# A change to a kernel

A Trainium2 kernel in raw Bass. Each change is traced through the code before it is run; then its result is given, and at the end why.

## The inputs

From the reference program:

~~~python
D_MODEL = 1024
BATCH = 1
SEQ = 256
DEPTH = 2
PLE_DIM = 256
NSA_HEADS = 8
NSA_HEAD_DIM = 64
NSA_GROUPS = 2
NSA_Q_PER_GROUP = NSA_HEADS // NSA_GROUPS
CMP_BLOCK = 32
CMP_STRIDE = 16
CMP_HIDDEN = 4 * NSA_HEAD_DIM
SLC_BLOCK = 64
N_SELECT = 16
WINDOW = 512
Q_BLOCK = 128
RET_HEADS = 4
RET_HEAD_DIM = 128
RET_CHUNK = 128
ROPE_BASE = 10000.0
D_FF = 4 * D_MODEL
EPS = 1e-6
MASK_VALUE = -1e30
FORCE_SCORE = 1e4
NSA_Q_W = NSA_HEADS * NSA_HEAD_DIM
NSA_KV_W = NSA_GROUPS * NSA_HEAD_DIM
NSA_GATE_W = 3 * NSA_HEADS
RET_W = RET_HEADS * RET_HEAD_DIM
IN_SPLITS = (NSA_Q_W, NSA_KV_W, NSA_KV_W, NSA_KV_W, NSA_KV_W, NSA_KV_W, NSA_KV_W, NSA_GATE_W,
             RET_W, RET_W, RET_W, RET_W, D_MODEL, D_MODEL)
D_IN = sum(IN_SPLITS)
HEAD_DIM = 64
MIX_WIDTH = D_MODEL
SB_WIDTH = MIX_WIDTH // 2
SB_HEADS = SB_WIDTH // HEAD_DIM
SSM_WIDTH = MIX_WIDTH - SB_WIDTH
SSM_GROUP = 16
SSM_GROUPS = SSM_WIDTH // SSM_GROUP
SSM_STATE = 64
DSA_HEADS = MIX_WIDTH // HEAD_DIM
def setup_inputs(seed=0):
    out = dict(first_inputs(seed))
    for name, value in second_inputs(seed + 1).items():
        if name != "x":
            out[name + "_2"] = value
    return out
def setup_inputs(seed=0):
    import zlib
    import numpy as np
    out = dict(_drawn_inputs(seed))
    spreads = {}
    factors = {'nsa_q_norm': 3.943,
     'nsa_k_norm': 3.636,
     'cmp_pos_k': 6.391,
     'cmp_pos_v': 2.844,
     'norm_ple': 3.099,
     'ssm_log_dt_2': 45.424,
     'ssm_lam_re_2': 64.0,
     'ssm_lam_im_2': 41.56,
     'ssm_b_re_2': 58.056,
     'ssm_b_im_2': 51.784,
     'ssm_c_re_2': 50.904,
     'ssm_c_im_2': 56.312,
     'ssm_b_glu_2': 53.031}
    for name, (base, spread) in spreads.items():
        noise = np.random.default_rng([zlib.crc32(name.encode()), seed]).standard_normal(out[name].shape)
        drawn = base * np.exp(spread * noise) if base else spread * noise
        out[name] = __import__('jax').numpy.asarray(drawn.astype(out[name].dtype))
    for name, factor in factors.items():
        out[name] = (out[name] * factor).astype(out[name].dtype)
    return out
~~~

## The kernel

This version passes the check below. Parts that the changes do not touch are left out, as marked.

~~~python
from contextlib import ExitStack
import numpy as np
import concourse.bass as bass
from concourse import mybir
F32 = mybir.dt.float32
F32R = mybir.dt.float32r
ALU = mybir.AluOpType
ACT = mybir.ActivationFunctionType
AX_X = mybir.AxisListType.X
P = 128
S = 256
TT = S // P
D = 1024
KT = D // P
DEPTH = 2
DFF = 4 * D
FB = DFF // P
BANK = 512
SLOT = 4096
RING = 3
EPS = 1e-6
MASKED = -1e30
HEADS, DH, GROUPS = 8, 64, 2
NCMP, CMP_STRIDE, CMP_LEN, CMP_HID = 16, 16, 32, 256
Z_Q, Z_KC, Z_VC, Z_KS, Z_VS, Z_KW, Z_VW, Z_GATE = 0, 512, 640, 768, 896, 1024, 1152, 1280
Z_RQ, Z_RK, Z_RV, Z_RG, Z_MA, Z_MB, D_IN = 1304, 1816, 2328, 2840, 3352, 4376, 5400
# ... lines 27 to 29 left out
ALPHA = (2 * DEPTH) ** 0.25
# ... lines 31 to 46 left out
CONST_AT = {}
# ... lines 48 to 56 left out
        lo, hi = CONST_AT[name]
# ... lines 58 to 71 left out
    far = np.exp(lg[None, :, None] * (diff[:, None] + P))
# ... lines 73 to 96 left out
def _mlp_tiles(pre):
# ... lines 98 to 100 left out
    return order + [f"{pre}ff2.7"]
TILES = [f"in{c}" for c in range(N_IN)] + ["up_nsa", "up_ret", "out0", "out1"] + _mlp_tiles("")
TILES += ["gate0", "gate1"]
assert len(TILES) % RING == 0
HID_SLOTS = 2
def _mlp_names(pre, n, kind):
# ... lines 107 to 117 stand in the diff
TILES2 += _mlp_tiles("B.")
SPLITS = [f"in{c}" for c in range(N_IN)] + ["out0", "out1"] + _mlp_tiles("") + ["gate0", "gate1"]
SPLITS2 = ["sbo0", "sbo1"] + _mlp_tiles("A.") + ["dso0", "dso1"] + _mlp_tiles("B.")
def _places(splits):
# ... lines 122 to 128 stand in the diff
    places.update((name, first[name]) for name in splits if name in first)
    return places
PLACES, PLACES2 = _places(SPLITS), _places(SPLITS2)
def split_halves(name):
    return KT * (D_IN - (N_IN - 1) * BANK) // 2 if name == f"in{N_IN - 1}" else SLOT // 2
POOL_SPLITS = [f"in{c}" for c in range(N_IN)] + ["out0", "out1", "sbo0", "sbo1", "dso0", "dso1"]
class Signal:
    def __init__(self, sem, per_layer, start=0):
        self.sem, self.per_layer, self.start = sem, per_layer, start
# ... lines 138 to 144 left out
class Steps:
    def __init__(self, where):
        self.where, self.count, self.last = where, {}, None
    def up(self, signal, by=1):
        self.count[signal] = self.count.get(signal, 0) + by
        self.last = signal
        return signal.sem
    def at(self, signal, n):
        return self.where.value(signal, n)
    def reached(self):
        return self.at(self.last, self.last.start + self.count[self.last])
    def check(self):
        bad = {s.sem.name: (n, s.per_layer) for s, n in self.count.items() if n != s.per_layer}
        assert not bad, bad
class Line:
    def __init__(self, banks, names, ready, saved):
        self.banks, self.names, self.ready, self.saved, self.at = banks, names, ready, saved, 0
    def next(self, name):
        assert self.names[self.at] == name, (self.names[self.at], name)
        self.at += 1
        return self.banks[(self.at - 1) % 2], self.at
    def nth_save(self, name):
        return self.names.index(name) + 3
    def again(self, names):
# ... lines 169 to 179 stand in the diff
    shape[axis] = n
    return ap.broadcast_to(shape)
# ... lines 182 to 184 left out
def program(nc, ctx, I, out):
# ... lines 186 to 191 left out
    def sig(name, per_layer=0, start=0):
        return Signal(ctx.enter_context(nc.semaphore(name)), per_layer, start)
    ring = [sb(f"ring{i}", [P, SLOT]) for i in range(RING)]
    x = sb("x", [P, TT, D])
    hT = sb("hT", [P, KT, S])
    big = sb("big", [P, TT * D_IN])
    scr = sb("scr", [P, 2304])
    rows = sb("rows", [P, 2048])
    tmp = sb("tmp", [P, 2048])
    const = sb("const", [P, CONST_W])
    work = sb("work", [P, 10848])
    tiny = sb("tiny", [P, 512])
    p_sb = sb("p_sb", [P, TT, PLE])
    pT = sb("pT", [P, 2, S])
    psum = ctx.enter_context(nc.psum_tensor("psum", [P, 8 * BANK], F32))
    bank = [psum[:, b * BANK:(b + 1) * BANK] for b in range(8)]
    scores = psum[:, 4 * BANK:8 * BANK]
    K = {name: const[:, lo:hi] for name, (lo, hi) in CONST_AT.items()}
# ... lines 210 to 220 left out
    ht_hi, ht_lo = wide_digits("ht_hi"), wide_digits("ht_lo")
    HALF = SLOT // 2
# ... lines 223 to 229 stand in the diff
    def part(lo, width, pattern=None, **sizes):
        ap = work[:, lo:lo + width]
        return ap.rearrange(pattern, **sizes) if pattern else ap
# ... lines 233 to 245 left out
    for kind, j0, nj, place in W1_PARTS:
# ... lines 247 to 262 left out
    ptb = scr[:, 0:2048].rearrange("p (b t) -> p b t", t=P)
# ... lines 264 to 267 left out
    mx, sums, wts = tiny[:, 120:136], tiny[:, 136:152], tiny[:, 152:168]
# ... lines 269 to 281 left out
    act_step, dve_step, pool_step = sig("act_step", 62), sig("dve_step", 51), sig("pool_step", 23)
# ... lines 283 to 309 left out
    BATCHES = [(0, 0, 4), (1, 0, 2), (1, 2, 2)]
    def batch_heads(b):
        _, h0, nh = BATCHES[b]
        return [4 * g + h for g in range(GROUPS) for h in range(h0, h0 + nh)]
    def batch_view(b):
        keys = (BATCHES[b][0] + 1) * P
# ... lines 316 to 322 left out
    def pe_kit(pe, st, wide_, aux_, tiles, splits, places):
        tile = {"at": 0, "owed": 0}
        def mm(o, lhsT, rhs, start, stop, signal=None):
            ins = pe.matmul(o, lhsT, rhs, start=start, stop=stop)
            if signal:
                ins.then_inc(st.up(signal), 1)
            elif tile["owed"]:
                ins.then_inc(st.up(tile_used, tile["owed"]), tile["owed"])
                tile["owed"] = 0
        def tp(o, in_, n=P, signal=None):
            ins = pe.transpose(o, in_, ident[0:n, 0:n])
            if signal:
                ins.then_inc(st.up(signal), 1)
            elif tile["owed"]:
                ins.then_inc(st.up(tile_used, tile["owed"]), tile["owed"])
                tile["owed"] = 0
        def next_tile(name, k, m):
            n = tile["at"]
            assert tiles[n] == name
            pe.wait_ge(tile_in[n % RING].sem, st.at(tile_in[n % RING], 16 * (n // RING + 1)))
            tile["at"] += 1
            return w_tile(n, (k, m))
        def tile_done():
            tile["owed"] += 1
        def turn_rows(names, source, ready=None, counts=(0, 0)):
            for n, name in enumerate(names):
                t, half = divmod(n, 2)
                if ready and half == 0:
                    pe.wait_ge(ready.sem, st.at(ready, counts[t]))
                b, nth = aux_.next(name)
                pe.wait_ge(aux_.saved.sem, st.at(aux_.saved, nth))
                for k in range(4):
                    lo = (4 * half + k) * P
                    tp(b[:, k * P:(k + 1) * P], source[:, t, lo:lo + P],
                       signal=aux_.ready if k == 3 else None)
# ... lines 358 to 363 left out
        def project(fills, names, between, saved=None, counts=(0, 0)):
# ... lines 365 to 392 left out
        def units_by_tile(line, names, w, col=0):
            for n, name in enumerate(names):
                b, nth = line.next(name)
                pe.wait_ge(line.saved.sem, st.at(line.saved, nth))
                for u in range(2):
                    lo = col + (2 * n + u) * P
                    for k in range(KT):
                        mm(b[:, u * S:(u + 1) * S], w[:, k, lo:lo + P], hT[:, k, :], k == 0, k == KT - 1,
                           line.ready if u == 1 and k == KT - 1 else None)
        def wait_split(name, half):
            signal, n = lower_digits(name, splits)
            pe.wait_ge(signal.sem, st.at(signal, 2 * n + half + 1))
        def next_split(name, k, m):
            next_tile(name, k, m)
            halves = [w_hi[place][:, 0:k * m // 2].rearrange("p (k n) -> p k n", k=k // 2) for place in places[name]]
            lo = w_lo[(tile["at"] - 1) % RING][:, 0:k * m].rearrange("p (k n) -> p k n", k=k)
            return lo, lambda kk, cols_: halves[kk // (k // 2)][:, kk % (k // 2), cols_]
        def products(o, a_hi, a_lo, b_hi, b_lo, start, stop, signal):
            mm(o, a_lo, b_hi, start, False)
            mm(o, a_hi, b_lo, False, False)
            mm(o, a_hi, b_hi, False, stop, signal)
# ... lines 414 to 430 left out
        def mlp(pre, turns, between=None):
# ... lines 432 to 467 left out
            def ff2(n):
                lo, hi = next_split(f"{pre}ff2.{n}", 4, D)
                wait_split(f"{pre}ff2.{n}", 1)
                pe.wait_ge(hid_lo_ready.sem, st.at(hid_lo_ready, FB // 2 * mlp_nth(pre) + 2 * n + 2))
                for q in range(4):
                    t, c = divmod(q, 2)
                    for k in range(4):
# ... lines 475 to 477 left out
                        tok, col = slice(t * P, (t + 1) * P), slice(c * BANK, (c + 1) * BANK)
# ... lines 479 to 482 left out
                tile_done()
# ... lines 484 to 487 left out
            ff2(7)
# ... lines 489 to 495 stand in the diff
        mm, tp, next_tile, tile_done = kit.mm, kit.tp, kit.next_tile, kit.tile_done
        turn_rows, rows_by_tile = kit.turn_rows, kit.rows_by_tile
        def chunk(c, between=None):
            kit.rows_by_split(wide_, [f"c{c}t{t}" for t in range(TT)], f"in{c}", ht_split, (2, 4),
                              min(BANK, D_IN - c * BANK), between)
        def score_batch(b):
            t, h0, nh = BATCHES[b]
            view, keys = batch_view(b)
# ... lines 504 to 511 left out
        def turn_probs(b):
            pe.wait_ge(probs_ready.sem, st.at(probs_ready, b + 1))
            for n in range(4):
                bk, nth = aux_.next(f"pt{b}.{n}")
                pe.wait_ge(aux_.saved.sem, st.at(aux_.saved, nth))
                for k in range(4):
                    lo = (4 * n + k) * P
                    tp(bk[:, k * P:(k + 1) * P], rows[:, lo:lo + P], signal=aux_.ready if k == 3 else None)
        def weigh_values(b, o, last_signal):
# ... lines 521 to 542 left out
        b, nth = aux_.next("cols")
# ... lines 544 to 569 left out
        b, nth = aux_.next("hid")
# ... lines 571 to 591 left out
        b, nth = aux_.next("kcT")
# ... lines 593 to 606 left out
        b, nth = aux_.next("pcT")
# ... lines 608 to 612 left out
        o, nth = wide_.next("o0")
# ... lines 614 to 618 left out
        o, nth = wide_.next("o1")
# ... lines 620 to 650 left out
        b, nth = aux_.next("pT")
# ... lines 652 to 690 left out
        def turn(t):
            for half in range(2):
                kit.turn_token(t, half, aux_.saved, aux_.nth_save(f"out{2 * t + half}"))
# ... lines 694 to 703 left out
    def act_rsqrt(st, act, dst, src, scale, eps, signal=None, power=-0.5):
        act.activation(dst, src, ACT.Ln, bias=eps_col[eps], scale=scale).then_inc(st.up(act_step), 1)
        act.wait_ge(st.last.sem, st.reached())
        act.activation(dst, dst, ACT.Exp, scale=power).then_inc(st.up(signal or act_step), 1)
# ... lines 708 to 711 left out
    def act_norm(st, act, signal=None, power=-0.5, squares=gate_t):
        for t in range(TT):
            act.activation(squares[:, t, :], x[:, t, :], ACT.Square, accum_out=nss[:, t:t + 1]).then_inc(st.up(act_step), 1)
        act.wait_ge(st.last.sem, st.reached())
        act_rsqrt(st, act, nrr, nss, 1.0 / D, EPS, signal, power)
    def act_split(st, act, tiles, splits, name, halves=(0, 1)):
        n = tiles.index(name)
        act.wait_ge(tile_in[n % RING].sem, st.at(tile_in[n % RING], 16 * (n // RING + 1)))
        places, width = PLACES if splits is SPLITS else PLACES2, split_halves(name)
        for h in halves:
# ... lines 722 to 728 stand in the diff
                .then_inc(st.up(w_hi_ready), 1)
    def lower_digits(name, splits):
        mine = [n for n in splits if (n in POOL_SPLITS) == (name in POOL_SPLITS)]
        return (w_lo_pool if name in POOL_SPLITS else w_lo_ready), mine.index(name)
    def lower_split(st, eng, tiles, splits, name):
        for h in range(2):
            lower_half(st, eng, tiles, splits, name, h)
    def lower_half(st, eng, tiles, splits, name, h):
        n, nth = tiles.index(name), splits.index(name)
        signal, _ = lower_digits(name, splits)
# ... lines 739 to 743 left out
    def hidden_pairs(name):
        kind, _, num = name.rpartition(".")
# ... lines 746 to 770 left out
        wide_, aux_ = wide.again(WIDE), aux.again(AUX)
# ... lines 772 to 799 left out
        hid, nth = aux_.banks[aux_.names.index("hid") % 2], aux_.names.index("hid") + 1
# ... lines 801 to 812 left out
        kv, nth = aux_.banks[aux_.names.index("w2") % 2], aux_.names.index("w2") + 1
# ... lines 814 to 829 left out
        b, nth = wide_.next("o0")
# ... lines 831 to 837 left out
        b, nth = wide_.next("o1")
# ... lines 839 to 883 left out
        wide_, aux_ = wide.again(WIDE), aux.again(AUX)
        def tt(o, a, b, op):
            return dve.tensor_tensor(o, a, b, op)
        def tsc(o, a, s1, op0, s2=None, op1=None):
            return dve.tensor_scalar(o, a, s1, s2, op0, op1) if op1 else dve.tensor_scalar(o, a, s1, None, op0)
        def copy(o, a):
            return dve.tensor_copy(o, a)
# ... lines 891 to 923 left out
        def save_probs(b):
            for n in range(4):
                bk, nth = aux_.next(f"pt{b}.{n}")
                dve.wait_ge(aux_.ready.sem, st.at(aux_.ready, nth))
                copy(scr[:, n * BANK:(n + 1) * BANK], bk).then_inc(st.up(aux_.saved), 1)
        b, nth = aux_.next("cols")
# ... lines 930 to 933 left out
        b, nth = aux_.next("zc")
# ... lines 935 to 961 left out
        for n, (col, r0, nh) in enumerate(((Z_KS, 12, 2), (Z_KW, 16, 2))):
# ... lines 963 to 973 left out
        b, nth = aux_.next("k")
        dve.wait_ge(aux_.ready.sem, st.at(aux_.ready, nth))
        tsc(kT.rearrange("p k t -> p (k t)"), b, cols[:, C_K:C_K + 1], ALU.mult).then_inc(st.up(aux_.saved), 1)
        b, nth = aux_.next("hid")
# ... lines 978 to 986 left out
        b, nth = aux_.next("w2")
        dve.wait_ge(kc_ready.sem, st.at(kc_ready, 1))
        tt(vz, bc(b[:, DH:2 * DH], 1, 4), bc(K["own_rows"], 2, DH), ALU.mult).then_inc(st.up(aux_.saved), 1)
        b, nth = aux_.next("kcT")
# ... lines 991 to 1025 left out
        b, nth = aux_.next("pcT")
# ... lines 1027 to 1046 left out
        b, nth = aux_.next("pT")
# ... lines 1048 to 1207 left out
    lrr = tiny[:, 350:352]
    lmv = tiny[:, 352:356].rearrange("p (t n) -> p t n", t=TT)
    lbn = tiny[:, 356:380].rearrange("p (t n) -> p t n", t=TT)
    dqT = part(0, 2048, "p (b t) -> p b t", t=S)
    dkT = part(2048, 1024, "p (v t) -> p v t", t=S)
    dv = part(3072, 512, "p (t n) -> p t n", t=TT)
# ... lines 1214 to 1220 stand in the diff
    (P_LR, P_LI, P_Y, P_TH, P_W, P_E, P_KQ, P_RED, P_HA, P_SN, P_CS, P_SIN, P_CM1, P_COS, P_MAG, P_NR, P_T1,
# ... lines 1222 to 1231 left out
    y_placed_dve, y_placed_act, y_ready = sig("y_placed_dve"), sig("y_placed_act"), sig("y_ready")
# ... lines 1233 to 1247 stand in the diff
        return [(dst[32 * jl:32 * jl + 32, :, :, w], src[32 * w:32 * w + 32, :, jl, :]) for w in range(CH) for jl in range(4)]
# ... lines 1249 to 1301 left out
    def pe_tail(pe, st):
        wide_, aux_ = wide.again(WIDE2), aux.again(AUX2)
        kit = pe_kit(pe, st, wide_, aux_, TILES2, SPLITS2, PLACES2)
        mm, tp, next_tile, tile_done = kit.mm, kit.tp, kit.next_tile, kit.tile_done
# ... lines 1306 to 1375 left out
        b, nth = wide_.next("kk")
# ... lines 1377 to 1401 left out
        b, nth = wide_.next("sv1")
# ... lines 1403 to 1421 left out
        for half in range(2):
# ... lines 1423 to 1442 left out
        def project_and_mlp(pre, name, norm):
            kit.project([f"{pre}out{n}" for n in range(4)], [f"{name}0", f"{name}1"], lambda: turn(norm, 0))
            turn(norm, 1)
            kit.mlp(pre, 4 * (norm > 1), lambda: turn(norm + 1, 0) if norm == 1 else None)
        def turn(norm, t):
            for half in range(2):
                kit.turn_token(t, half, ln_done, 4 * (norm - 1) + 2 * t + half + 1)
# ... lines 1450 to 1453 left out
        kit.units_by_tile(wide_, ["qi"], w)
        b, nth = wide_.next("kiw")
# ... lines 1456 to 1463 left out
        def index_scores(t):
            if t == 0:
                pe.wait_ge(wide_.saved.sem, st.at(wide_.saved, wide_.nth_save("kiw")))
            else:
                pe.wait_ge(idx_relu.sem, st.at(idx_relu, 1))
            keys = (t + 1) * P
# ... lines 1470 to 1475 left out
        kit.units_by_tile(wide_, ["dk"], w)
        b, nth = wide_.next("dv")
        pe.wait_ge(wide_.saved.sem, st.at(wide_.saved, nth))
        for t in range(TT):
            for k in range(KT):
                mm(b[:, t * S:(t + 1) * S], hT[:, k, t * P:(t + 1) * P], w[:, k, S:2 * S], k == 0, k == KT - 1,
# ... lines 1482 to 1541 stand in the diff
        def save(name, dst, lo=0, hi=BANK, scale=1.0, rows_=slice(0, P), last=True):
            b, nth = wide_.next(name)
            act.wait_ge(wide_.ready.sem, st.at(wide_.ready, nth))
            act.activation(dst, b[rows_, lo:hi], ACT.Copy, scale=scale) \
                .then_inc(st.up(wide_.saved if last else act_step), 1)
            return b
# ... lines 1548 to 1550 left out
        def high(norm, t):
            for half in range(2):
                n = 2 * t + half
                act.wait_ge(turned.sem, st.at(turned, 4 * (norm - 1) + n + 1))
# ... lines 1555 to 1558 left out
        act.activation(R[P_DT], R[P_DT], ACT.Exp).then_inc(st.up(dt_ready), 1)
# ... lines 1560 to 1563 left out
        def place(dst, src, signal):
# ... lines 1565 to 1586 left out
        b, nth = wide_.next("kk")
# ... lines 1588 to 1590 left out
        for w, lo, to, n in shifts:
# ... lines 1592 to 1672 left out
        b, nth = wide_.next("kiw")
        act.wait_ge(wide_.ready.sem, st.at(wide_.ready, nth))
        act.wait_ge(kiz_zero.sem, st.at(kiz_zero, 1))
        for hl in range(4):
            act.activation(kiz[32 * hl:32 * hl + 32, hl, :], b[0:32, 0:S], ACT.Copy).then_inc(st.up(act_step), 1)
        act.activation(wi, b[:, S:S + 16], ACT.Copy, scale=IDX_DIM ** -0.5 * IDX_HEADS ** -0.5) \
            .then_inc(st.up(wide_.saved), 1)
        def index_relu(t):
            act.wait_ge(idx_ready.sem, st.at(idx_ready, t + 1))
            if t:
                act.wait_ge(idx_summed.sem, st.at(idx_summed, 1))
            n = IDX_HEADS * (t + 1) * P
            act.activation(relu_[:, 0:n], scores[:, 0:n], ACT.Relu).then_inc(st.up(idx_relu), 1)
        index_relu(0)
        b, nth = wide_.next("dk")
        act.wait_ge(wide_.ready.sem, st.at(wide_.ready, nth))
        for f in range(2):
            src = b[64 * f:64 * f + 64, :].rearrange("p (u t) -> p u t", t=S)
            for r in range(2):
                act.activation(dkT[64 * r:64 * r + 64].rearrange("p (u f) t -> p f u t", f=2)[:, f], src, ACT.Copy) \
# ... lines 1693 to 1718 stand in the diff
            high(3, t)
        act_mlp(st, act, wide_, "B.", TILES2, SPLITS2)
        for t in range(TT):
            ln_deviation(4, t)
    def dve_tail(dve, st):
        wide_, aux_ = wide.again(WIDE2), aux.again(AUX2)
        def tt(o, a, b, op):
            return dve.tensor_tensor(o, a, b, op)
        def tsc(o, a, s1, op0, s2=None, op1=None):
            return dve.tensor_scalar(o, a, s1, s2, op0, op1) if op1 else dve.tensor_scalar(o, a, s1, None, op0)
        def stt(o, a, s1, b, op0, op1):
            return dve.scalar_tensor_tensor(out=o, in0=a, scalar=s1, in1=b, op0=op0, op1=op1)
        def copy(o, a):
            return dve.tensor_copy(o, a)
# ... lines 1733 to 1739 left out
        def split_turned(names):
            for n, name in enumerate(names):
                t, half = divmod(n, 2)
                b, nth = aux_.next(name)
                dve.wait_ge(aux_.ready.sem, st.at(aux_.ready, nth))
                hi, lo = (v[:, 4 * half:4 * half + 4, t * P:(t + 1) * P] for v in (ht_hi, ht_lo))
                b4 = b.rearrange("p (k t) -> p k t", t=P)
                copy(hi, b4).then_inc(st.up(dve_step), 1)
                dve.wait_ge(st.last.sem, st.reached())
                tt(lo, b4, hi.bitcast(F32), ALU.subtract).then_inc(st.up(aux_.saved), 1)
        def add_projected(pre, t, c):
            b, nth = aux_.next(f"{pre}out{2 * t + c}")
            dve.wait_ge(aux_.ready.sem, st.at(aux_.ready, nth))
            xv = x[:, t, c * BANK:(c + 1) * BANK]
            stt(xv, xv, ALPHA, b, ALU.mult, ALU.add).then_inc(st.up(aux_.saved), 1)
# ... lines 1755 to 1759 left out
        def layer_norm(n, add, between=None, turned_first=None):
            dve.wait_ge(ln_in.sem, st.at(ln_in, 32 * n))
            for t in range(TT):
# ... lines 1763 to 1780 left out
                if t == 0 and between:
                    between()
        def low(norm, n):
            t, half = divmod(n, 2)
            hi, lo = (v[:, 4 * half:4 * half + 4, t * P:(t + 1) * P] for v in (ht_hi, ht_lo))
# ... lines 1786 to 1798 stand in the diff
        save_turned([f"A.x{n}" for n in range(4)])
# ... lines 1800 to 1823 left out
        for _ in range(8):
# ... lines 1825 to 1973 left out
        def y_out(half):
# ... lines 1975 to 1979 left out
            for dst, src in y_pieces(half)[8:16]:
                copy(dst, src).then_inc(st.up(y_placed_dve), 1)
# ... lines 1982 to 1986 left out
        for t in range(TT):
            b, nth = aux_.next(f"ao{t}")
            dve.wait_ge(aux_.ready.sem, st.at(aux_.ready, nth))
            hi, lo = (v[:, 0:4, t * P:(t + 1) * P] for v in (ht_hi, ht_lo))
            b4 = b.rearrange("p (k t) -> p k t", t=P)
            copy(hi, b4).then_inc(st.up(dve_step), 1)
            dve.wait_ge(st.last.sem, st.reached())
            tt(lo, b4, hi.bitcast(F32), ALU.subtract).then_inc(st.up(aux_.saved), 1)
        dve.wait_ge(wide_.saved.sem, st.at(wide_.saved, wide_.nth_save("glu1")))
        tt(y1, y1, ge, ALU.mult).then_inc(st.up(dve_step), 1)
        dve.wait_ge(st.last.sem, st.reached())
# ... lines 1998 to 2004 stand in the diff
            save_x(1)
        def save_x(n):
            t, half = divmod(n, 2)
            dve.wait_ge(turned.sem, st.at(turned, 4 + n + 1))
            copy(hT[:, 4 * half:4 * half + 4, t * P:(t + 1) * P],
                 scores[:, n * BANK:(n + 1) * BANK].rearrange("p (k t) -> p k t", t=P)).then_inc(st.up(x_turned), 1)
# ... lines 2011 to 2014 left out
        def top_keys(t):
            keys = (t + 1) * P
# ... lines 2017 to 2021 left out
            for h in range(1, IDX_HEADS):
                dve.wait_ge(st.last.sem, st.reached())
                stt(s, rl[:, h, :], wi[:, 8 * t + h:8 * t + h + 1], s, ALU.mult, ALU.add) \
                    .then_inc(st.up(idx_summed if h == IDX_HEADS - 1 else dve_step), 1)
            dve.wait_ge(st.last.sem, st.reached())
            d = s[:, t * P:(t + 1) * P]
            tt(d, d, K["causal"], ALU.add).then_inc(st.up(dve_step), 1)
# ... lines 2029 to 2035 left out
            dve.wait_ge(st.last.sem, st.reached())
            tsc(a, a, MASKED, ALU.add).then_inc(st.up(dve_step), 1)
# ... lines 2038 to 2080 stand in the diff
        pool.wait_ge(aux.saved.sem, st.at(aux.saved, 2))
# ... lines 2082 to 2088 stand in the diff
        sp.dma_start(x[:, :, :], I["x"][0].rearrange("(t p) n -> p t n", p=P)).then_inc(x_in.sem, 16)
        sp.dma_start(const[:, :], I["const"]).then_inc(const_in.sem, 16)
# ... lines 2091 to 2194 left out
    I = {name[3:]: nc.dram_tensor(name, a.shape, mybir.dt.from_np(a.dtype), kind="ExternalInput").ap()
         for name, a in arrays.items()}
# ... lines 2197 to 2199 left out
~~~

## The check

Each version is built for the chip and then run in the instruction-level simulator with its race detector on. The run must end, and the outputs must be finite and agree with the reference within bounds. A version can fail by a data race, a semaphore race, a deadlock, NaN or inf, wrong values, a read of memory that it has not written, or a refusal by the build. The simulator fills memory that was never written with NaN and refuses most reads of bytes that still belong to an earlier tile.

## Change 1, to the kernel above

~~~diff
--- before.py
+++ after.py
@@ -107,11 +107,10 @@
     return [f"{pre}{kind}{i}" for i in range(n)]
 WIDE2 = ["sq0", "sq1", "kk"] + [f"b4.{n}" for n in range(8)] + ["sk0", "sk1", "sv0", "sv1", "sA0", "sA1", "sB0", "sB1"]
 WIDE2 += ["glu0", "glu1"] + _mlp_names("A.", FB // 2, "f")
-WIDE2 += ["qi", "kiw", "dk", "dv", "dq0", "dq1", "dq2", "dq3", "do0", "do1", "do2", "do3"] + _mlp_names("B.", FB // 2, "f")
+WIDE2 += ["qi", "kiw", "dk", "dv", "dq0", "dq1", "dq2", "dq3", "do0", "do1", "dt0"]
+WIDE2 += ["do2", "dt1", "do3", "dt2", "do4", "dt3", "do5", "dt4", "dt5"] + _mlp_names("B.", FB // 2, "f")
 AUX2 = _mlp_names("A.", 4, "x") + ["ct0", "ct1"] + [f"bu{q}" for q in range(4)] + [f"cs{h}" for h in range(8)]
 AUX2 += ["y0", "y1", "ao0", "ao1"] + _mlp_names("A.", 4, "out")
-AUX2 += [f"pt{b}.{n}" for b in range(3) for n in range(4)] + [f"do{n}" for n in range(4)]
-AUX2 += _mlp_names("B.", 4, "out")
 TILES2 = ["sb3", "sb0", "sb1", "sb2", "glu", "sbo0", "sbo1"]
 TILES2 += _mlp_tiles("A.")
 TILES2 += ["ds3", "ds2", "ds0", "ds1", "dso0", "dso1"]
@@ -122,7 +121,8 @@
     pairs = (("work", "big"), ("tmp", "rows"))
     late = {"in0": ("work", "zb"), "in1": ("tmp", "rows"), "in2": ("work", "scr"), "in3": ("tmp", "rows"),
             "in4": ("hT", "work"), "in5": ("z0", "big"), "in6": ("scr", "zb"), "in7": ("work", "zb"),
-            "in8": ("hT", "work"), "in9": ("hT", "work"), "in10": ("hT", "work")}
+            "in8": ("hT", "work"), "in9": ("hT", "work"), "in10": ("hT", "work"),
+            "dso0": ("big", "big_a"), "dso1": ("big_b", "work")}
     first = {"ff1.0": ("scr", "z"), "A.ff1.0": ("scr", "z"), "B.ff1.0": ("scr", "z")}
     turn = [name for name in splits if name not in late]
     places = {name: late[name] if name in late else pairs[turn.index(name) % 2] for name in splits}
@@ -169,11 +169,12 @@
         return Line(self.banks, names, self.ready, self.saved)
 class Kit:
     def __init__(self, mm, tp, next_tile, tile_done, turn_rows, rows_by_tile, units_by_tile, rows_by_split, mlp, finish,
-                 turn_token, project):
+                 turn_token, project, next_split, wait_split, products):
         self.mm, self.tp, self.next_tile, self.tile_done = mm, tp, next_tile, tile_done
         self.turn_rows, self.rows_by_tile, self.units_by_tile = turn_rows, rows_by_tile, units_by_tile
         self.rows_by_split, self.mlp, self.finish = rows_by_split, mlp, finish
         self.turn_token, self.project = turn_token, project
+        self.next_split, self.wait_split, self.products = next_split, wait_split, products
 def bc(ap, axis, n):
     ap = ap.unsqueeze(axis)
     shape = list(ap.shape)
@@ -223,7 +224,8 @@
     w_hi = {name: digits(f"w_hi_{name}", buffer, lo, HALF)
             for name, buffer, lo in (("work", "work", FB * S), ("big", "big", FB * S), ("tmp", "tmp", 0),
                                      ("rows", "rows", 0), ("hT", "hT", 0), ("zb", "work", 1536), ("scr", "scr", 0),
-                                     ("z", "big", FB * S - HALF), ("z0", "big", 6 * BANK))}
+                                     ("z", "big", FB * S - HALF), ("z0", "big", 6 * BANK),
+                                     ("big_a", "big", HALF), ("big_b", "big", 2 * HALF))}
     w_lo = [digits(f"w_lo{i}", f"ring{i}", 0, SLOT) for i in range(RING)]
     rows_t = rows[:, :].rearrange("p (t n) -> p t n", t=TT)
     gate_t = scr[:, 0:TT * D].rearrange("p (t n) -> p t n", t=TT)
@@ -489,7 +491,7 @@
         def finish():
             assert tile["at"] == len(tiles) and not tile["owed"]
         return Kit(mm, tp, next_tile, tile_done, turn_rows, rows_by_tile, units_by_tile, rows_by_split, mlp, finish,
-                   turn_token, project)
+                   turn_token, project, next_split, wait_split, products)
     def pe_layer(pe, st):
         wide_, aux_ = wide.again(WIDE), aux.again(AUX)
         kit = pe_kit(pe, st, wide_, aux_, TILES, SPLITS, PLACES)
@@ -722,7 +724,8 @@
             place = places[name][h]
             earlier = [tiles.index(o) for o in splits[:splits.index(name)] if place in places[o]]
             before = [TILES.index(o) - len(TILES) for o in SPLITS if place in PLACES[o]]
-            n_used = (before + earlier)[-1] + 1 + RING
+            used = before + earlier
+            n_used = used[-1] + 1 + RING if used else 0
             if n_used > 0:
                 act.wait_ge(tile_used.sem, st.at(tile_used, n_used))
             act.activation(w_hi[place][:, 0:width], ring[n % RING][:, h * width:(h + 1) * width], ACT.Copy) \
@@ -1214,7 +1217,8 @@
     qiT = part(3584, 512, "p (b t) -> p b t", t=S)
     kiz = part(4096, 1024, "p (h t) -> p h t", t=S)
     relu_ = part(5120, 2048)
-    isc, irep, iadd = part(7168, 384), part(7552, 384), part(7936, 384)
+    isc, irep = part(7168, 384), part(7552, 384)
+    iadd = irep
     m8 = tiny[:, 470:478]
     wi = tiny[:, 480:496]
     dob = big[:, 0:2048].rearrange("p (t n) -> p t n", t=TT)
@@ -1233,15 +1237,25 @@
     ln_stats, ln_done = sig("ln_stats"), sig("ln_done")
     idx_ready, idx_relu, idx_summed = sig("idx_ready"), sig("idx_relu"), sig("idx_summed")
     kiz_zero = sig("kiz_zero")
-    dsc_ready, dsc_read, dmax_ready, dexp_ready, dprobs_ready = (sig(n) for n in (
-        "dsc_ready", "dsc_read", "dmax_ready", "dexp_ready", "dprobs_ready"))
-    DSA_BATCHES = [(0, 0, 16), (1, 0, 8), (1, 8, 8)]
-    def dsa_view(b):
-        keys = (DSA_BATCHES[b][0] + 1) * P
-        return scores.rearrange("p (i n) -> p i n", n=keys), keys
-    def slots(b):
-        _, h0, nh = DSA_BATCHES[b]
+    dsc_ready, dsc_read, dmax_ready, dexp_ready, masked = (sig(n) for n in (
+        "dsc_ready", "dsc_read", "dmax_ready", "dexp_ready", "masked"))
+    dpt_ready, dpt_saved_dve, dpt_saved_act, dhigh_ready, dso_ready = (sig(n) for n in (
+        "dpt_ready", "dpt_saved_dve", "dpt_saved_act", "dhigh_ready", "dso_ready"))
+    DSA_GROUPS = [(0, 0, 8), (1, 0, 4), (1, 4, 4), (1, 8, 4), (0, 8, 8), (1, 12, 4)]
+    logit = [rows[:, 0:1024], rows[:, 1024:2048], tmp[:, 0:1024], tmp[:, 1024:2048], big[:, 6144:7168], big[:, 7168:8192]]
+    prob = [scr[:, 0:1024], scr[:, 1024:2048], part(6144, 1024), hT[:, 0:4, :].rearrange("p a b -> p (a b)"),
+            hT[:, 4:8, :].rearrange("p a b -> p (a b)"), part(6144, 1024)]
+    dmx = tiny[:, 0:48].rearrange("p (g n) -> p g n", n=8)
+    dsums, dwts = (tiny[:, lo:lo + 32].rearrange("p (t h) -> p t h", t=TT) for lo in (48, 80))
+    def group_scores(g):
+        keys = (DSA_GROUPS[g][0] + 1) * P
+        return scores[:, 1024 * (g % 2):1024 * (g % 2) + 1024].rearrange("p (i n) -> p i n", n=keys), keys
+    def slots(g):
+        _, h0, nh = DSA_GROUPS[g]
         return [h0 + 2 * n for n in range(nh // 2)] + [h0 + 2 * n + 1 for n in range(nh // 2)]
+    def group_out(g, *tables):
+        t, h0, nh = DSA_GROUPS[g]
+        return [v[:, h0 // 2:(h0 + nh) // 2, t * P:(t + 1) * P] for v in tables]
     def y_pieces(half):
         src = ge[:, half * BANK:(half + 1) * BANK].rearrange("p (q l k) -> p q l k", q=2, l=4)
         dst = yT[:, 2 * half:2 * half + 2, :].rearrange("p q (k w) -> p q k w", w=CH)
@@ -1482,60 +1496,120 @@
                    wide_.ready if t == 1 and k == KT - 1 else None)
         tile_done()
         index_scores(1)
-        for c in range(2):
-            w = next_tile(f"ds{c}", KT, BANK)
-            kit.units_by_tile(wide_, [f"dq{2 * c}", f"dq{2 * c + 1}"], w)
-            tile_done()
-        def dsa_scores(b):
-            t, _, _ = DSA_BATCHES[b]
-            view, keys = dsa_view(b)
-            if b == 0:
+        w = next_tile("ds0", KT, BANK)
+        kit.units_by_tile(wide_, ["dq0", "dq1"], w)
+        tile_done()
+        def dsa_scores(g):
+            t, _, _ = DSA_GROUPS[g]
+            view, keys = group_scores(g)
+            if g < 2:
                 pe.wait_ge(idx_relu.sem, st.at(idx_relu, 2))
-                pe.wait_ge(wide_.saved.sem, st.at(wide_.saved, wide_.nth_save("dq3")))
+                pe.wait_ge(wide_.saved.sem, st.at(wide_.saved, wide_.nth_save("dq1")))
             else:
-                pe.wait_ge(dsc_read.sem, st.at(dsc_read, b))
-            hs = slots(b)
+                pe.wait_ge(dsc_read.sem, st.at(dsc_read, g - 1))
+            if g > 2:
+                pe.wait_ge(wide_.saved.sem, st.at(wide_.saved, wide_.nth_save("dq2" if g == 3 else "dq3")))
+            hs = slots(g)
             half = len(hs) // 2
             for n in [m + half * f for m in range(half) for f in range(2)]:
                 h = hs[n]
                 r = slice(64 * (h % 2), 64 * (h % 2) + 64)
                 mm(view[:, n, :], dqT[r, h // 2, t * P:(t + 1) * P], dkT[r, h // 4, 0:keys], True, True,
                    dsc_ready if n == len(hs) - 1 else None)
-        def dsa_probs(b):
-            pe.wait_ge(dprobs_ready.sem, st.at(dprobs_ready, b + 1))
-            for n in range(4):
-                bk, nth = aux_.next(f"pt{b}.{n}")
-                pe.wait_ge(aux_.saved.sem, st.at(aux_.saved, nth))
+        def turn_probs(g):
+            for half in range(2):
+                pe.wait_ge(dexp_ready.sem, st.at(dexp_ready, 2 * g + half + 1))
+                if g:
+                    saved = dpt_saved_act if half else dpt_saved_dve
+                    pe.wait_ge(saved.sem, st.at(saved, g))
                 for k in range(4):
-                    lo = (4 * n + k) * P
-                    tp(bk[:, k * P:(k + 1) * P], rows[:, lo:lo + P], signal=aux_.ready if k == 3 else None)
-        def dsa_values(b):
-            t, h0, nh = DSA_BATCHES[b]
-            pe.wait_ge(aux_.saved.sem, st.at(aux_.saved, aux_.nth_save(f"pt{b}.3")))
-            place = {h: n for n, h in enumerate(slots(b))}
-            for half in range(nh // 8):
-                o, nth = wide_.next(f"do{b + 1 if b else half}")
-                pe.wait_ge(wide_.saved.sem, st.at(wide_.saved, nth))
-                for hl in range(8):
-                    h = h0 + 8 * half + hl
-                    for kt in range(t + 1):
-                        last = kt == t
-                        mm(o[:, hl * DH:(hl + 1) * DH], ptb[:, place[h] * (t + 1) + kt, :],
-                           dv[:, kt, (h // 4) * DH:(h // 4 + 1) * DH], kt == 0, last,
-                           wide_.ready if last and hl == 7 else None)
+                    lo = (4 * half + k) * P
+                    tp(bank[2 + half][:, k * P:(k + 1) * P], logit[g][:, lo:lo + P], signal=dpt_ready if k == 3 else None)
+        def weigh_values(g):
+            t, h0, nh = DSA_GROUPS[g]
+            o, nth = wide_.next(f"do{g}")
+            pe.wait_ge(wide_.saved.sem, st.at(wide_.saved, nth))
+            pe.wait_ge(dpt_saved_dve.sem, st.at(dpt_saved_dve, g + 1))
+            pe.wait_ge(dpt_saved_act.sem, st.at(dpt_saved_act, g + 1))
+            place = {h: n for n, h in enumerate(slots(g))}
+            for hl in range(nh):
+                h = h0 + hl
+                for kt in range(t + 1):
+                    blk = place[h] * (t + 1) + kt
+                    mm(o[:, hl * DH:(hl + 1) * DH], prob[g][:, blk * P:(blk + 1) * P],
+                       dv[:, kt, (h // 4) * DH:(h // 4 + 1) * DH], kt == 0, kt == t,
+                       wide_.ready if kt == t and hl == nh - 1 else None)
+        def turn_out(g):
+            t, h0, nh = DSA_GROUPS[g]
+            o, nth = wide_.next(f"dt{g}")
+            pe.wait_ge(wide_.saved.sem, st.at(wide_.saved, max(nth, wide_.nth_save(f"do{g}"))))
+            for k in range(nh // 2):
+                lo = (h0 // 2 + k) * P
+                tp(o[:, k * P:(k + 1) * P], dob[:, t, lo:lo + P], signal=wide_.ready if k == nh // 2 - 1 else None)
+        def project_out(t, ks, group, between=None):
+            pe.wait_ge(wide_.saved.sem, st.at(wide_.saved, wide_.nth_save(f"dt{group}")))
+            tok = slice(t * P, (t + 1) * P)
+            for c in range(2):
+                lo, hi = dso[c]
+                kit.wait_split(f"dso{c}", ks[0] // 4)
+                for k in ks:
+                    last = k == KT - 1
+                    kit.products(scores[:, (2 * t + c) * BANK:(2 * t + c + 1) * BANK], ht_hi[:, k, tok], ht_lo[:, k, tok],
+                                 hi(k, slice(0, BANK)), lo[:, k, :], k == 0, last, dso_ready if last else None)
+                if between and c == 0:
+                    between()
+        w = next_tile("ds1", KT, BANK)
+        def query_unit(b, blk, signal=None):
+            for k in range(KT):
+                mm(b[:, blk % 2 * S:(blk % 2 + 1) * S], w[:, k, blk * P:(blk + 1) * P], hT[:, k, :], k == 0, k == KT - 1,
+                   signal if k == KT - 1 else None)
+        b, nth = wide_.next("dq2")
+        pe.wait_ge(wide_.saved.sem, st.at(wide_.saved, nth))
+        query_unit(b, 0)
         dsa_scores(0)
         dsa_scores(1)
-        dsa_probs(0)
-        dsa_values(0)
+        query_unit(b, 1, wide_.ready)
         dsa_scores(2)
-        dsa_probs(1)
-        dsa_values(1)
-        dsa_probs(2)
-        dsa_values(2)
-        pe.wait_ge(wide_.saved.sem, st.at(wide_.saved, wide_.nth_save("do3")))
-        kit.turn_rows([f"do{n}" for n in range(4)], dob)
-        pe.wait_ge(aux_.saved.sem, st.at(aux_.saved, aux_.nth_save("do3")))
-        project_and_mlp("B.", "dso", 3)
+        b, nth = wide_.next("dq3")
+        pe.wait_ge(wide_.saved.sem, st.at(wide_.saved, nth))
+        query_unit(b, 2)
+        dsa_scores(3)
+        query_unit(b, 3, wide_.ready)
+        tile_done()
+        pe.wait_ge(aux_.saved.sem, st.at(aux_.saved, aux_.nth_save(aux_.names[-1])))
+        turn_probs(0)
+        dsa_scores(4)
+        dsa_scores(5)
+        turn_probs(1)
+        weigh_values(0)
+        turn_probs(2)
+        weigh_values(1)
+        turn_out(0)
+        turn_probs(3)
+        weigh_values(2)
+        turn_out(1)
+        turn_probs(4)
+        weigh_values(3)
+        turn_out(2)
+        dso = [kit.next_split(f"dso{c}", KT, BANK) for c in range(2)]
+        pe.wait_ge(dsc_read.sem, st.at(dsc_read, 5))
+        project_out(0, range(0, 4), 0)
+        turn_probs(5)
+        weigh_values(4)
+        turn_out(3)
+        weigh_values(5)
+        turn_out(4)
+        pe.wait_ge(dsc_read.sem, st.at(dsc_read, 6))
+        project_out(1, range(0, 2), 1)
+        project_out(0, range(4, 8), 4)
+        turn_out(5)
+        project_out(1, range(2, 4), 2)
+        project_out(1, range(4, 6), 3)
+        project_out(1, range(6, 8), 5, lambda: turn(3, 0))
+        tile_done()
+        tile_done()
+        turn(3, 1)
+        kit.mlp("B.", 4)
     def act_tail(act, st):
         wide_, aux_ = wide.again(WIDE2), aux.again(AUX2)
         norm = [0]
@@ -1693,26 +1767,51 @@
                     .then_inc(st.up(wide_.saved if f == r == 1 else act_step), 1)
         save("dv", flat(dv))
         index_relu(1)
-        for n in range(4):
+        def save_dq(n):
             save(f"dq{n}", flat(dqT[:, 2 * n:2 * n + 2, :]), scale=DH ** -0.5)
-        def dsa_exp(b):
-            nh = DSA_BATCHES[b][2]
-            act.wait_ge(dmax_ready.sem, st.at(dmax_ready, b + 1))
-            e = rows[:, :].rearrange("p (i n) -> p i n", i=nh)
-            for n in range(nh):
-                act.activation(e[:, n, :], e[:, n, :], ACT.Exp, bias=mx[:, n:n + 1],
-                                     accum_out=sums[:, n:n + 1]) \
-                    .then_inc(st.up(dexp_ready if n == nh - 1 else act_step), 1)
+        def dsa_exp(g):
+            t, h0, nh = DSA_GROUPS[g]
+            act.wait_ge(dmax_ready.sem, st.at(dmax_ready, g + 1))
+            e = logit[g].rearrange("p (i n) -> p i n", i=nh)
+            for n, h in enumerate(slots(g)):
+                act.activation(e[:, n, :], e[:, n, :], ACT.Exp, bias=dmx[:, g, n:n + 1], accum_out=dsums[:, t, h:h + 1]) \
+                    .then_inc(st.up(act_step if (n + 1) % (nh // 2) else dexp_ready), 1)
+        def save_probs(g):
+            act.wait_ge(dpt_ready.sem, st.at(dpt_ready, 2 * g + 2))
+            act.activation(prob[g][:, BANK:2 * BANK], bank[3], ACT.Copy).then_inc(st.up(dpt_saved_act), 1)
+        def high_out(g):
+            n = wide_.names.index(f"dt{g}")
+            hi, = group_out(g, ht_hi)
+            act.wait_ge(wide_.ready.sem, st.at(wide_.ready, n + 1))
+            act.activation(hi, wide_.banks[n % 2][:, 0:DSA_GROUPS[g][2] * DH].rearrange("p (k t) -> p k t", t=P), ACT.Copy) \
+                .then_inc(st.up(dhigh_ready), 1)
+        save_dq(0)
+        act.wait_ge(idx_summed.sem, st.at(idx_summed, 2))
+        act_split(st, act, TILES2, SPLITS2, "dso0")
+        save_dq(1)
         dsa_exp(0)
-        dsa_o = [dob[:, 0, 0:512], dob[:, 0, 512:1024], dob[:, 1, 0:512], dob[:, 1, 512:1024]]
-        save("do0", dsa_o[0])
-        save("do1", dsa_o[1])
+        save_dq(2)
         dsa_exp(1)
-        save("do2", dsa_o[2])
         dsa_exp(2)
-        act_split(st, act, TILES2, SPLITS2, "dso0")
-        save("do3", dsa_o[3])
-        act_split(st, act, TILES2, SPLITS2, "dso1")
+        act_split(st, act, TILES2, SPLITS2, "dso1", (0,))
+        dsa_exp(3)
+        save_dq(3)
+        save_probs(0)
+        act_split(st, act, TILES2, SPLITS2, "dso1", (1,))
+        save_probs(1)
+        dsa_exp(4)
+        save_probs(2)
+        dsa_exp(5)
+        high_out(0)
+        save_probs(3)
+        high_out(1)
+        save_probs(4)
+        high_out(2)
+        save_probs(5)
+        for g in (3, 4, 5):
+            high_out(g)
+        wide_.at = wide_.names.index("B.f0")
+        st.count[wide_.saved] += 2 * len(DSA_GROUPS)
         act_split(st, act, TILES2, SPLITS2, "B.ff1.0")
         for t in range(TT):
             ln_deviation(3, t)
@@ -1786,13 +1885,13 @@
             dve.wait_ge(ht_high.sem, st.at(ht_high, 4 * (norm > 1) + n + 1))
             tt(lo, scores[:, n * BANK:(n + 1) * BANK].rearrange("p (k t) -> p k t", t=P), hi.bitcast(F32), ALU.subtract) \
                 .then_inc(st.up(ht_split), 1)
-        def norm_and_split(pre, norm):
+        def norm_and_split(pre, norm, add):
             def first_token_done():
                 lower_half(st, dve, TILES2, SPLITS2, f"{pre}ff1.0", 0)
             def first_token_turned():
                 low(norm, 0)
                 low(norm, 1)
-            layer_norm(norm, lambda t, c: add_projected(pre, t, c), first_token_done, first_token_turned)
+            layer_norm(norm, add, first_token_done, first_token_turned)
             low(norm, 2)
             low(norm, 3)
             lower_half(st, dve, TILES2, SPLITS2, f"{pre}ff1.0", 1)
@@ -1998,7 +2097,7 @@
         copy(ht_hi[:, 4:8, :], yT).then_inc(st.up(dve_step), 1)
         dve.wait_ge(st.last.sem, st.reached())
         tt(ht_lo[:, 4:8, :], yT, ht_hi[:, 4:8, :].bitcast(F32), ALU.subtract).then_inc(st.up(y_ready), 1)
-        norm_and_split("A.", 1)
+        norm_and_split("A.", 1, lambda t, c: add_projected("A.", t, c))
         dve_mlp(st, dve, "A.", TILES2, SPLITS2)
         def first_token():
             save_x(0)
@@ -2038,43 +2137,72 @@
             dve.wait_ge(st.last.sem, st.reached())
             d = a[:, t * P:(t + 1) * P]
             tt(d, d, K["causal"], ALU.add).then_inc(st.up(dve_step), 1)
+            dve.wait_ge(st.last.sem, st.reached())
+            tt(a, a, K["rel"][:, S - keys:S], ALU.add).then_inc(st.up(masked), 1)
         top_keys(0)
         top_keys(1)
-        def logits(b):
-            t, _, nh = DSA_BATCHES[b]
-            view, keys = dsa_view(b)
-            dve.wait_ge(dsc_ready.sem, st.at(dsc_ready, b + 1))
-            if b:
-                dve.wait_ge(aux_.saved.sem, st.at(aux_.saved, aux_.nth_save(f"pt{b - 1}.3")))
-            e = rows[:, :].rearrange("p (i n) -> p i n", n=keys)
-            hs = slots(b)
-            for n, h in enumerate(hs):
+        def logits(g):
+            t, _, nh = DSA_GROUPS[g]
+            view, keys = group_scores(g)
+            dve.wait_ge(dsc_ready.sem, st.at(dsc_ready, g + 1))
+            dve.wait_ge(masked.sem, st.at(masked, 2))
+            e = logit[g].rearrange("p (i n) -> p i n", n=keys)
+            far = iadd[:, 0:P] if t == 0 else iadd[:, P:384]
+            for n, h in enumerate(slots(g)):
                 slope = float(np.float32(2.0 ** (-8.0 * (h + 1) / DSA_HEADS)))
-                stt(e[:, n, :], K["rel"][:, S - keys:S], slope, view[:, n, :], ALU.mult, ALU.add) \
+                stt(e[:, n, :], far, slope, view[:, n, :], ALU.mult, ALU.add) \
                     .then_inc(st.up(dsc_read if n == nh - 1 else dve_step), 1)
-            dve.wait_ge(st.last.sem, st.reached())
-            tt(e, e, bc(iadd[:, 0:P] if t == 0 else iadd[:, P:384], 1, nh), ALU.add).then_inc(st.up(dve_step), 1)
-            dve.wait_ge(st.last.sem, st.reached())
-            dve.tensor_reduce(mx[:, 0:nh], e, AX_X, ALU.max, negate=True).then_inc(st.up(dmax_ready), 1)
-        def probabilities(b):
-            _, _, nh = DSA_BATCHES[b]
-            _, keys = dsa_view(b)
-            dve.wait_ge(dexp_ready.sem, st.at(dexp_ready, b + 1))
-            dve.reciprocal(wts[:, 0:nh], sums[:, 0:nh]).then_inc(st.up(dve_step), 1)
-            dve.wait_ge(st.last.sem, st.reached())
-            e = rows[:, :].rearrange("p (i n) -> p i n", n=keys)
-            tt(e, e, bc(wts[:, 0:nh], 2, keys), ALU.mult).then_inc(st.up(dprobs_ready), 1)
-        for b in range(3):
-            logits(b)
-            probabilities(b)
-            if b:
-                dve.wait_ge(wide_.saved.sem, st.at(wide_.saved, wide_.nth_save(f"do{b}")))
-            for n in range(4):
-                bk, nth = aux_.next(f"pt{b}.{n}")
-                dve.wait_ge(aux_.ready.sem, st.at(aux_.ready, nth))
-                copy(scr[:, n * BANK:(n + 1) * BANK], bk).then_inc(st.up(aux_.saved), 1)
-        split_turned([f"do{n}" for n in range(4)])
-        norm_and_split("B.", 3)
+            dve.wait_ge(dve_step.sem, st.at(dve_step, dve_step.start + st.count[dve_step]))
+            dve.wait_ge(dsc_read.sem, st.at(dsc_read, g + 1))
+            dve.tensor_reduce(dmx[:, g, 0:nh], e, AX_X, ALU.max, negate=True).then_inc(st.up(dmax_ready), 1)
+        def save_probs(g):
+            dve.wait_ge(dpt_ready.sem, st.at(dpt_ready, 2 * g + 1))
+            copy(prob[g][:, 0:BANK], bank[2]).then_inc(st.up(dpt_saved_dve), 1)
+        def normalise(g):
+            t, h0, nh = DSA_GROUPS[g]
+            n = wide_.names.index(f"do{g}")
+            w = dwts[:, t, h0:h0 + nh]
+            dve.wait_ge(dexp_ready.sem, st.at(dexp_ready, 2 * g + 2))
+            dve.reciprocal(w, dsums[:, t, h0:h0 + nh]).then_inc(st.up(dve_step), 1)
+            dve.wait_ge(st.last.sem, st.reached())
+            dve.wait_ge(wide_.ready.sem, st.at(wide_.ready, n + 1))
+            tt(dob[:, t, h0 * DH:(h0 + nh) * DH].rearrange("p (h d) -> p h d", d=DH),
+               wide_.banks[n % 2][:, 0:nh * DH].rearrange("p (h d) -> p h d", d=DH), bc(w, 2, DH), ALU.mult) \
+                .then_inc(st.up(wide_.saved), 1)
+        def low_out(g):
+            n = wide_.names.index(f"dt{g}")
+            hi, lo = group_out(g, ht_hi, ht_lo)
+            dve.wait_ge(dhigh_ready.sem, st.at(dhigh_ready, g + 1))
+            tt(lo, wide_.banks[n % 2][:, 0:DSA_GROUPS[g][2] * DH].rearrange("p (k t) -> p k t", t=P), hi.bitcast(F32),
+               ALU.subtract).then_inc(st.up(wide_.saved), 1)
+        for g in range(4):
+            logits(g)
+        save_probs(0)
+        logits(4)
+        save_probs(1)
+        logits(5)
+        normalise(0)
+        save_probs(2)
+        normalise(1)
+        low_out(0)
+        save_probs(3)
+        normalise(2)
+        low_out(1)
+        save_probs(4)
+        normalise(3)
+        low_out(2)
+        save_probs(5)
+        normalise(4)
+        low_out(3)
+        normalise(5)
+        low_out(4)
+        low_out(5)
+        def add_sparse(t, c):
+            n = 2 * t + c
+            dve.wait_ge(dso_ready.sem, st.at(dso_ready, n + 1))
+            xv = x[:, t, c * BANK:(c + 1) * BANK]
+            stt(xv, xv, ALPHA, scores[:, n * BANK:(n + 1) * BANK], ALU.mult, ALU.add).then_inc(st.up(dve_step), 1)
+        norm_and_split("B.", 3, add_sparse)
         dve_mlp(st, dve, "B.", TILES2, SPLITS2)
         layer_norm(4, lambda t, c: add_mlp(4, t, c))
     def pool_tail(pool, st):
@@ -2082,7 +2210,10 @@
         for v in (cd0, b4, ca4, near.rearrange("p j w m -> p (j w) m"), states[:, :, :, 0:1].rearrange("p r j k -> p (r j) k"),
                   magtab[:, :, 0:1]):
             pool.memset(v, 0.0).then_inc(st.up(zeroed), 1)
-        for name in ("sbo0", "sbo1", "dso0", "dso1"):
+        for name in ("sbo0", "sbo1"):
+            lower_split(st, pool, TILES2, SPLITS2, name)
+        pool.wait_ge(masked.sem, st.at(masked, 2))
+        for name in ("dso0", "dso1"):
             lower_split(st, pool, TILES2, SPLITS2, name)
     @block.sync
     def _(sp):
~~~

### Trace

1. Hunks in order.
   - WIDE2/AUX2: `do4`, `do5` and `dt0..dt5` join the wide line; the sparse names leave aux.
   - `late`: dso0 -> big, big_a; dso1 -> big_b, work. Kit exports three more functions. `w_hi` gains big_a (2048–4096) and big_b (4096–6144).
   - act_split tolerates an empty `used`.
   - `iadd = irep`.
   - New semaphores, six groups, logit/prob/dmx/dsums/dwts.
   - PE, Act and DVE attention rewritten; `add` is a parameter of norm_and_split; Pool waits on `masked`.

2. Does removing two names from `turn` shift the alternating places? Two removals preserve parity, so B tiles keep their pairs. `B.ff2.0` finds dso0 and dso1 through `place in places[o]` for big and work. big_a and big_b have no earlier user by name, so act_split waits on no tile there. Act reaches the split after `idx_summed` 2, which depends on index scores that PE issues after the A MLP. Closed.

3. Memory map. In `big`: dob 0–2048, big_a to 4096, big_b to 6144, logit[4] and [5] to 8192, big 8192–10240, with size 10800. In `work`: relu_ 5120–7168, prob[2]/prob[5] 6144–7168, irep 7552–7936, w_hi work 8192–10240. The old iadd (7936–8320) would have met w_hi work; the alias removes that overlap. How `a` is formed from irep is in left-out lines. Width 384 = 128 + 256 suits the same per-t slices, and nothing printed contradicts an in-place use.

4. Mask arithmetic. `a` ends as 0, or as about -1e30 or lower, then gains rel, and `stt(e, far, slope, view, mult, add)` gives slope*(mask+rel)+score. The smallest slope is 2^-8, so masked entries stay at about -4e27 or lower and exp yields 0. The rel term keeps its value where the mask is 0. Finite and equivalent.

5. Score banks. Group g uses scores half g%2, two banks. Slots put even heads first: 4x128 or 2x256 = 512 columns, exactly one bank, with odd heads in the other. The Trainium skill's PSUM page says different row tiles must not write one bank at once; the two 64-row tiles therefore stay in separate banks. Groups 0 and 1 wait idx_relu 2. Group g>=2 waits dsc_read g-1, meaning group g-2 was read. Queries: g=2 needs heads 4–7 (dq1), g=3 needs dq2, g=4 and g=5 need dq3; `"dq2" if g == 3 else "dq3"` matches.

6. Exp halves. With nh=8, dexp_ready rises at n=3 and 7; with nh=4, at n=1 and 3. Each covers 512 columns, matching `2 * g + half + 1`. Bias uses slot order, dsums uses head order, and normalise reads head order. The max waits both dve_step and dsc_read, so all stt writes have landed.

7. turn_probs: bank 2 is saved by DVE, bank 3 by Act; PE waits each count >= g. Values: g=0 raises dpt_ready 1, 2; g=3 raises 7, 8; g=5 raises 11, 12. The first use waits A.out3 saved. The aux bank numbers are in left-out lines; the wait fits banks 2 and 3.

8. Wide line, with do0 at index i: do0 i, do1 i+1, dt0 i+2, do2 i+3, dt1 i+4, do3 i+5, dt2 i+6, do4 i+7, dt3 i+8, do5 i+9, dt4 i+10, dt5 i+11. PE order is weigh 0, 1, turn 0, weigh 2, turn 1, ..., weigh 5, turn 4, turn 5, and DVE saves in the same order. dt1 waits max(i+5, i+4): saves through dt0, hence do1 too. dt5: both values are i+12, so do5 is saved.

9. Can wide_.saved be raised by Act and DVE out of order? Act's last save before the handover is dq3. PE's dsa_scores(4) waits for it and precedes weigh_values(0), on which normalise(0) waits. In the other direction Act's f0 save follows PE f0, after `project_out(..., 5)` has waited dt5. No mixed count, and Act adds 12 to its own tally and sets `wide_.at`.

10. Deadlock trace. Act: save_dq(0), idx_summed 2, dso0 split (its ring slot was ds2's, released by an index_scores(1) matmul), save_dq(1). PE dq2 needs only dq0 saved, then scores(0) needs dq1. dsa_exp(0) needs logits(0); save_dq(2) needs query_unit 1, which follows scores(1). scores(3) needs dq2 and dsc_read 2, both reached. DVE: logits 0–3, save_probs(0), logits(4) after PE turn_probs(0) and scores(4). Middle: normalise(1) needs weigh(1); low_out(0) needs Act high_out(0), after dsa_exp(5), which needs logits(5), earlier on DVE. save_probs(3) needs turn_probs(3), after turn_out(0). End: weigh(5) needs do4 saved, normalise(4) follows save_probs(5), whose turn_probs(5) PE has issued. turn_out(4) needs dt3 saved, from Act's final loop. No cycle.

11. Buffer reuse. prob[5] overwrites prob[2]: DVE first passes normalise(3), waiting do3 ready; Act waits dpt_ready 12. Both come after weigh_values(2) on PE, and the Trainium skill's TensorE page says matmuls complete in program order. prob[3] and prob[4] lie in hT, last read by query_unit 3, before turn_probs(3). `B.ff1.0` writes scr and z (6144–8192, logit[4] and [5]) after high_out(5), whose dt5 follows every probability read.

12. Projection. t=0 writes banks 4 and 5 after dsc_read 5 (group 4 read); t=1 writes 6 and 7 after dsc_read 6. k blocks: group 0 0–3, group 4 4–7; groups 1, 2, 3, 5 take pairs 0–1, 2–3, 4–5, 6–7. `ks[0] // 4` gives 0, 1, 0, 0, 1, 1, the right split half. start only at k=0 and stop at k=7, and no other first matmul enters those banks meanwhile.

13. turn(3,0) sits between t=1 c=0 and c=1, and needs only t=0's normalisation, fed by dso_ready 1 and 2, unless left-out layer_norm lines say otherwise. high(3,0) writes t=0 columns of ht_hi, while PE still reads only t=1 columns. Both tile_done calls come after the last product.

14. Pool's new wait on masked 2 is met by top_keys(1). w_lo_pool counting is unchanged: dso0 remains index 2.

15. tiny 0–112 becomes dmx, dsums, dwts. Whether anything live in the tail sits there is in left-out lines; printed tail names start at 350. Every column read is written first: dmx by the reduce, dsums by accum_out.

16. Weighing: riskiest is the two-engine wide_.saved, closed by the dq3 wait in dsa_scores(4); next the reuse of prob[2], closed by dpt_ready and do3 ready. Residual doubt is the unseen irep slicing and tiny layout. A pass is forecast.

Verdict before the run: it passes the check (chance of passing: 80 in 100).

### Result

The version passed the check. It also gave the right result on a Trainium2 chip.

## Why change 1 passed

A near version failed with a data race:

~~~text
RaceCondition: Single-core race (core 0)
READ(work) without proper synchronization with prior op WRITE(work) which is Activation instruction #682, but this READ is only synchronized with Activation instructions through #679.
Prior Instruction I-8147 : ACT Activation wait:S[wide_ready]>=150 out=[dt.float32@work_set:[[10848, 128], [1, 512]]] in=[dt.float32@psum_set+512:[[4096, 128], [1, 512]], 0, 1, 0] func=ActivationFunctionType.Relu  update:S[wide_saved]++1
Current Instruction I-8149 : ACT Activation wait:S[wide_saved]>=140 out=[dt.float32@work_set:[[10848, 128], [1, 512]]] in=[dt.float32@work_set:[[10848, 128], [1, 512]], 0, 1, 0] func=ActivationFunctionType.Square  update:S[act_step]++1
~~~

From that version to this one:

~~~diff
--- before.py
+++ after.py
@@ -1812,4 +1812,5 @@
             high_out(g)
         wide_.at = wide_.names.index("B.f0")
+        st.count[wide_.saved] += 2 * len(DSA_GROUPS)
         act_split(st, act, TILES2, SPLITS2, "B.ff1.0")
         for t in range(TT):
~~~

The easiest place to break was `wide_.saved`. In the sparse section DVE raises it: six times in `normalise` and six times in `low_out`, 12 in all. Act saves `dq0` to `dq3` before and the `B.f` units after. Two things must hold.

First, the increments must not mix. `dsa_scores(4)` waits for `dq3` ahead of the first `do` product, and the `dt5` wait in `project_out` stands ahead of the `B.` units.

Second, an engine's own tally must match the semaphore wherever a wait is built from that tally. `Steps.reached()` computes `self.last.start + self.count[self.last]`, and Act's count sees only Act's increments. `st.count[wide_.saved] += 2 * len(DSA_GROUPS)` adds the missing 2*6 = 12.

The near version lacks that line. Its Relu waits `S[wide_ready]>=150`; by `nth_save`'s offset its own save brings `wide_saved` to 152. Its Square waited for 140, exactly 12 short. PE had already needed at least 150 before that bank was refilled, so the wait held nothing back. The Square read `work` ordered only through Activation #679, while #682 wrote it.

The rule comes from the code and the message: a wait on an engine's own last increment must count other engines' increments of that semaphore too.

The trace in hindsight. The forecast was right. Step 9 decided it: it found the two-engine `wide_.saved`, closed the mixing with the `dq3` and `dt5` waits, and noted "adds 12 to its own tally". It did not follow that tally into `reached()`, the use where the near version failed.

Step 10 is false in "dt3 saved, from Act's final loop": `low_out(3)` on DVE raises `wide_.saved` for `dt3`; Act's loop supplies only `dhigh_ready`.

Steps 2, 4, 7, 10, 13 and 15 rested partly on left-out lines: earlier contents of `big`, the forming of `a`, aux banks, the `index_scores` release, `layer_norm` and the `tiny` layout. The pass settles those doubts for the simulator, and the chip gave the right result.

To carry over. When a change moves increments of a shared semaphore to another engine, check every wait built from a per-engine tally: the tally must include the other engine's increments, or a later self-wait is met early.
